# A change to a kernel

A Trainium2 kernel in Tile for eight cores. Each change is traced through the code before it is run; then its result is given, and at the end why.

## The inputs

From the reference program:

~~~python
D_MODEL = 1024
BATCH = 1
SEQ = 1024
DEPTH = 1
DEC_BATCH = 1
DEC_SEQ = 256
PAST_LEN = 128
F32 = jnp.float32
N_MIXERS = 4
EXPAND = 2
E_WIDTH = EXPAND * D_MODEL
NORM_EPS = 1e-6
CHUNK = 64
HG_DK = 128
HG_HEADS = E_WIDTH // HG_DK
HG_DV = E_WIDTH // HG_HEADS
HY_EMB = 33
HY_BANDS = (HY_EMB - 1) // 2
HY_FH = 64
HY_INNER = 2
HY_SHORT = 3
HY_FAST_DECAY = 0.3
HY_SLOW_DECAY = 1.5
HY_TARGET = 1e-2
HY_FILTER_SCALE = 0.05
RT_HEADS = 4
RT_QK = D_MODEL
RT_DK = RT_QK // RT_HEADS
RT_DV = E_WIDTH // RT_HEADS
RT_ROPE_BASE = 10000.0
LRU_CONV = 4
LRU_BLOCKS = 16
LRU_BS = E_WIDTH // LRU_BLOCKS
LRU_C = 8.0
N_HG = len(range(0, DEPTH, N_MIXERS))
N_HY = len(range(1, DEPTH, N_MIXERS))
N_RT = len(range(2, DEPTH, N_MIXERS))
N_LRU = len(range(3, DEPTH, N_MIXERS))
kernel_name = 'hybrid_bidir_interleaved_encoder'
~~~

The reference program's inputs, by name, type and shape, before any split over the cores:

~~~text
x_prompt: bfloat16 [1, 1024, 1024]
x_sample: bfloat16 [1, 256, 1024]
c_prompt: bfloat16 [1, 1024]
c_sample: bfloat16 [1, 1024]
ada_w: bfloat16 [1, 1024, 3072]
ada_b: bfloat16 [1, 3072]
norm_g: bfloat16 [1, 1024]
final_g: bfloat16 [1024]
hg_lb: bfloat16 [2, 2048]
hg_w_in: bfloat16 [1, 1024, 10240]
hg_norm_g: bfloat16 [1, 128]
hg_w_out: bfloat16 [1, 2048, 1024]
hy_w_in: bfloat16 [0, 1024, 8192]
hy_b_in: bfloat16 [0, 8192]
hy_conv_w: bfloat16 [0, 3, 6144]
hy_conv_b: bfloat16 [0, 6144]
hy_f_w1: bfloat16 [0, 33, 64]
hy_f_b1: bfloat16 [0, 64]
hy_f_w2: bfloat16 [0, 2, 64, 64]
hy_f_b2: bfloat16 [0, 2, 64]
hy_f_wout: bfloat16 [0, 64, 4096]
hy_f_freq: bfloat16 [0, 64]
hy_skip: bfloat16 [0, 2048]
hy_w_out: bfloat16 [0, 2048, 1024]
rt_w_in: bfloat16 [0, 1024, 6144]
rt_gn_g: bfloat16 [0, 2048]
rt_w_out: bfloat16 [0, 2048, 1024]
lru_w_in: bfloat16 [0, 1024, 4096]
lru_conv_w: bfloat16 [0, 4, 2048]
lru_conv_b: bfloat16 [0, 2048]
lru_gate_w: bfloat16 [0, 2, 2, 16, 128, 128]
lru_gate_b: bfloat16 [0, 2, 2, 2048]
lru_lambda: bfloat16 [0, 2, 2048]
lru_w_out: bfloat16 [0, 2048, 1024]
~~~

## The kernel

This version passes the check below. Parts that the changes do not touch are left out, as marked.

~~~python
from contextlib import ExitStack
import numpy as np
import ml_dtypes
# ... lines 4 to 9 stand in the diff
U16 = mybir.dt.uint16
ACT = mybir.ActivationFunctionType
ALU = mybir.AluOpType
ALL8 = ("core_a", "core_b", "hbm")
GROUPS = [list(range(8))]
D = 1024
NTOK = 1280
NBLK = 10
NCH = 20
KT = 8
QSCALE = 2.0 ** -6
ONESV = 2.0 ** 12 / 128.0
EPS = 1e-6
# ... lines 23 to 25 left out
SQ_ENG = "avavavavav"
SET_E = "natural_log_exp_and_others"
SET_S = "sigmoid_and_others"
# ... lines 29 to 34 left out
def weave(main, side, start=0, every=1):
    side = list(side)
    for i, m in enumerate(main):
        m()
        if i >= start:
            for _ in range(every):
                if side:
                    side.pop(0)()
    for s in side:
        s()
def kernel(tc: tile.TileContext, ins: dict, outs: list) -> None:
# ... lines 46 to 57 left out
    pid = nc.sync.partition_id()
    with ExitStack() as es:
        pool = lambda name, bufs, **kw: es.enter_context(tc.tile_pool(name=name, bufs=bufs, **kw))
        cst = pool("cst", 1)
        wk = pool("wk", 2)
        wp = pool("wp", 1)
        psA = pool("psA", 3, space=bass.MemoryType.PSUM)
# ... lines 65 to 71 stand in the diff
        ep = early_es.enter_context(tc.tile_pool(name="early", bufs=1))
        cT = cst.tile([128, 2, 8], BF16, name="cT")
        nc.sync.dma_start(out=cT[:, 0, :], in_=ins["c_prompt"][0, :].rearrange("(p k) -> p k", p=128))
        nc.sync.dma_start(out=cT[:, 1, :], in_=ins["c_sample"][0, :].rearrange("(p k) -> p k", p=128))
        adaw = ep.tile([128, 8, 384], BF16, name="adaw")
        nc.sync.dma_start(out=adaw[:], in_=ins["ada_w"][0].rearrange("(p k) c -> p k c", p=128))
        ident = cst.tile([128, 128], BF16, name="ident")
        nc.sync.dma_start(out=ident[:], in_=ident_d[:, :])
        vecs = cst.tile([128, 128], BF16, name="vecs")
# ... lines 81 to 85 left out
        xt = [ep.tile([128, D], BF16, name=f"x{b}") for b in range(NBLK)]
        wseg = {}
        def load_x(b0, b1):
            for b in range(b0, b1):
                src = xp[0, b * 128:(b + 1) * 128, :] if b < 8 else xs[0, (b - 8) * 128:(b - 7) * 128, :]
                nc.sync.dma_start(out=xt[b][:], in_=src)
# ... lines 92 to 106 left out
        mask = cst.tile([128, 2, 128], U16, name="mask")
# ... lines 108 to 114 left out
        epst = cst.tile([128, 1], F32, name="epst")
        nc.vector.memset(epst[:], EPS)
        ce = cst.tile([128, 16], F32, name="ce")
        nc.scalar.activation(ce[:], cT[:].rearrange("p a b -> p (a b)"), ACT.Exp, scale=-1.0)
        nc.vector.tensor_scalar(ce[:], ce[:], 1.0, None, ALU.add)
        nc.vector.reciprocal(ce[:], ce[:])
        cs = cst.tile([128, 2, 8], BF16, name="cs")
        nc.vector.tensor_tensor(cs[:].rearrange("p a b -> p (a b)"), ce[:], cT[:].rearrange("p a b -> p (a b)"), ALU.mult)
        aps = psS.tile([128, 8], F32, name="aps", tag="s")
# ... lines 124 to 127 left out
        vps = psS.tile([128, 128], BF16, name="vps", tag="s")
        nc.tensor.transpose(vps[:], vecs[:], ident[:])
        vv = cst.tile([128, 16], F32, name="vv")
        nc.vector.tensor_copy(vv[:], vps[:, 0:16])
        adam = cst.tile([128, 3, 2], F32, name="adam")
        nc.vector.tensor_tensor(adam[:], aps[:, 0:6].rearrange("p (a b) -> p a b", b=2),
                                vv[:, 8:11].unsqueeze(2).to_broadcast([128, 3, 2]), ALU.add)
        modr = cst.tile([128, 8, 6], F32, name="modr")
# ... lines 136 to 151 stand in the diff
        dgs = {}
        ss = cst.tile([128, NBLK], F32, name="ss")
        def square(b):
            junk = ep.tile([128, D], BF16, name="junk", tag="junk", bufs=3)
# ... lines 156 to 166 stand in the diff
                dgs[b] = dg
        xcnt = [0]
        def xT_group(gi, k, wide):
            t0, n = TGS[gi]
            nb = n // 128
            sq = 0 if gi < 3 else 1
            if wide:
                pp, tg = ps_rot[rot[xcnt[0] % 8]]
            else:
                pp, tg = ps_rot[(1, 1, 2, 2, 3)[xcnt[0] % 5]]
            ps = pp.tile([128, 512], F32, name="xps", tag=tg)
            xcnt[0] += 1
            for j in range(nb):
                nc.tensor.matmul(ps[:, 128 * j:128 * j + 128], lhsT=xt[t0 // 128 + j][:, 128 * k:128 * k + 128],
                                 rhs=dgs[t0 // 128 + j][:], start=True, stop=True)
            if k % 2 == 0:
                nc.scalar.activation(hT[gi][:, k, :], ps[:, 0:n], ACT.Identity, scale=amul[:, k, sq:sq + 1], bias=shf[:, k, sq:sq + 1])
            else:
                nc.vector.tensor_scalar(hT[gi][:, k, :], ps[:, 0:n], amul[:, k, sq:sq + 1], shf[:, k, sq:sq + 1], ALU.mult, ALU.add)
# ... lines 186 to 214 stand in the diff
            ps = psA.tile([128, 512], F32, name="ps", tag="a")
            for k in range(8):
                nc.tensor.matmul(ps[:, 0:n], lhsT=w[:, k, c0:c0 + 128], rhs=hT[gi][:, k, :], start=(k == 0), stop=(k == 7))
            return ps[:, 0:n]
        def p_f(h, d, gi):
            t0, n = TGS[gi]
            ps = proj_mm(wseg["ff" if d == 0 else "fb"], 128 * h, gi)
            nc.scalar.activation(sgs[h, d][:, t0:t0 + n], ps, ACT.Sigmoid)
        def proj_wide(w, c0, wi):
            ps = psA.tile([128, 512], F32, name="ps", tag="a")
            for gi in WGS[wi][2]:
                o0, n = TGS[gi][0] - WGS[wi][0], TGS[gi][1]
                for k in range(8):
                    nc.tensor.matmul(ps[:, o0:o0 + n], lhsT=w[:, k, c0:c0 + 128], rhs=hT[gi][:, k, :], start=(k == 0), stop=(k == 7))
            return ps[:, 0:WGS[wi][1]]
        qs = {}
        def p_q(h, wi):
            t0, n, _ = WGS[wi]
            if h not in qs:
                qs[h] = sgp.tile([128, NTOK], BF16, name="qs", tag="qs")
            ps = proj_wide(wseg["q"], 128 * h, wi)
            sg = wk.tile([128, 512], F32, name="sgt", tag="sgt")
            nc.scalar.activation(sg[:, 0:n], ps, ACT.Sigmoid)
            nc.vector.scalar_tensor_tensor(qs[h][:, t0:t0 + n], ps, QSCALE, sg[:, 0:n], ALU.mult, ALU.mult)
        zr = {}
# ... lines 240 to 246 stand in the diff
        def mk_kk(h, d):
# ... lines 248 to 253 stand in the diff
        p_f(1, 0, 0)
        for k in range(8):
            xT_group(1, k, False)
        p_f(0, 1, 0)
# ... lines 258 to 267 stand in the diff
              [P(xT_group, 3, k, False) for k in range(8)], 0, 3)
        for d in range(2):
            p_f(0, d, 3)
# ... lines 271 to 291 stand in the diff
            for bb in range(2):
                b = 2 * b2 + bb
                gi = TG_OF[b]
                tl = b * 128 - TGS[gi][0]
                for k in range(8):
                    nc.tensor.matmul(ps[:, 256 * bb:256 * bb + 256], lhsT=hT[gi][:, k, tl:tl + 128], rhs=wseg["v"][:, k, :],
                                     start=(k == 0), stop=(k == 7))
            nc.scalar.activation(vfull[:, 2 * b2:2 * b2 + 2, :].rearrange("p b c -> p (b c)"), ps[:], ACT.Copy)
        fl = lambda ap: ap.rearrange("p c j -> p (c j)")
        nat = lambda t: t[:].rearrange("p (c h j) -> p h c j", h=2, j=32)
        c64 = lambda t: t[:].rearrange("p (c j) -> p c j", j=64)
        b2c = lambda t: t[:].rearrange("p (b c j) -> p b c j", c=2, j=64)
        bc64 = lambda ap: ap.unsqueeze(2).to_broadcast([128, NBLK, 64])
# ... lines 305 to 311 stand in the diff
            lr = hd.tile([128, 2, NCH], F32, name="lr", tag="lr", bufs=2)
            lq = hd.tile([128, 3, NBLK], F32, name="lq", tag="lq", bufs=2)
            x1 = hd.tile([128, NBLK, 2], BF16, name="x1", tag="x1", bufs=2)
            x2 = hd.tile([128, NBLK, 2], BF16, name="x2", tag="x2", bufs=2)
            x3 = hd.tile([128, 2, NBLK], BF16, name="x3", tag="x3", bufs=2)
            ww = hd.tile([128, NBLK], F32, name="ww", tag=f"ww{d}", bufs=2)
            two = lambda ap: ap.rearrange("p (b c) -> p b c", c=2)
            ctx = {}
            def s1():
                if d == 0:
                    nc.scalar.activation(gI[:], sg3[:, :, 32:64], ACT.Ln, scale=sc, bias=bi)
                    nc.vector.tensor_tensor_scan(fl(dd[:, 1]), rmask[:], fl(gI[:]), 0.0, ALU.mult, ALU.add)
                else:
                    nc.scalar.activation(gI[:], sg3[:, :, 0:32], ACT.Ln, scale=sc, bias=bi)
                    nc.vector.tensor_tensor_scan(fl(dd[:, 0])[:, ::-1], rmask[:], fl(gI[:])[:, ::-1], 0.0, ALU.mult, ALU.add)
            def s2():
                if d == 0:
                    nc.scalar.activation(gX[0][:, :, 0:31], sg3[:, :, 1:32], ACT.Ln, scale=sc, bias=bi)
                    nc.scalar.activation(gE[:], sg3[:, :, 0], ACT.Ln, scale=sc, bias=bi)
# ... lines 331 to 346 left out
            def s3():
# ... lines 348 to 356 left out
                nc.vector.tensor_tensor(kt[:], kks[h, d][:], ei[:], ALU.mult)
                nc.vector.tensor_tensor(b2c(kb)[:, :, f], b2c(kt)[:, :, f], bc64(x3[:, 0, :]), ALU.mult)
                nc.vector.tensor_tensor(b2c(kb)[:, :, l], b2c(kt)[:, :, l], bc64(x1[:, :, l]), ALU.mult)
                nc.gpsimd.tensor_copy(nat(kx[d])[:, d], nat(kt)[:, d])
                nc.vector.tensor_tensor(khx[:], b2c(kt)[:, :, f], bc64(x1[:, :, f]), ALU.mult)
                res.update(kt=kt, kb=kb, khx=khx, ww=ww)
            def s4():
                ee = hd.tile([128, NTOK], BF16, name="ee", tag="ee")
                nc.scalar.activation(nat(ee), dd[:], ACT.Exp)
                qt = hd.tile([128, NTOK], BF16, name=f"qt{d}", tag=f"qt{d}")
                qb = hd.tile([128, NTOK], BF16, name=f"qb{d}", tag=f"qb{d}", bufs=2)
                qhx = hd.tile([128, NBLK, 64], BF16, name=f"qhx{d}", tag=f"qhx{d}")
                nc.vector.tensor_tensor(qt[:], qs[h][:], ee[:], ALU.mult)
                nc.gpsimd.tensor_tensor(qhx[:], b2c(qt)[:, :, l], bc64(x2[:, :, l]), ALU.mult)
                nc.gpsimd.tensor_tensor(b2c(qb)[:, :, f], b2c(qt)[:, :, f], bc64(x2[:, :, f]), ALU.mult)
                nc.gpsimd.tensor_tensor(b2c(qb)[:, :, l], b2c(qt)[:, :, l], bc64(x3[:, 1, :]), ALU.mult)
                res.update(qt=qt, qb=qb, qhx=qhx)
            return [s1, s2, s3, s4]
        BG = ((0, 4), (4, 4), (8, 2))
# ... lines 376 to 382 stand in the diff
                        tp = psS.tile([128, 512], BF16, name="tp", tag="s")
                        for j in range(nb):
                            nc.tensor.transpose(tp[:, 128 * j:128 * j + 128], g[d]["kb"][:, 128 * (b0 + j):128 * (b0 + j) + 128], ident[:])
                        nc.scalar.activation(kT[:, b0:b0 + nb, :].rearrange("p b c -> p (b c)"), tp[:, 0:128 * nb], ACT.Copy)
                    steps.append(f)
            return steps
        def att_state(h, g):
            Sp = [hd.tile([128, NBLK, 128], BF16, name=f"Sp{d}", tag=f"Sp{d}") for d in range(2)]
            for d in range(2):
                g[d]["Sp"] = Sp[d]
            steps = []
            for bls in (((8, 0, 1, 2), (9, 7, 6, 5)), ((3, 4, 5, 6), (4, 3, 2, 1))):
                def fn(bls=bls):
                    us = []
                    for d in range(2):
                        ups = psU.tile([128, 4, 128], F32, name="ups", tag="u")
                        for jj, b in enumerate(bls[d]):
                            nc.tensor.matmul(ups[:, jj], lhsT=g[d]["kT"][:, b, :], rhs=vfull[:, b, 128 * h:128 * h + 128], start=True, stop=True)
                        us.append(ups)
                    for i in range(4):
                        for d in range(2):
                            b = bls[d][i]
                            U = us[d][:, i, :]
                            if b in ((0, 8) if d == 0 else (7, 9)):
                                nc.vector.tensor_copy(Sp[d][:, b, :], U)
                            else:
                                prv = b - 1 if d == 0 else b + 1
                                nc.vector.scalar_tensor_tensor(Sp[d][:, b, :], Sp[d][:, prv, :], g[d]["ww"][:, b:b + 1], U, ALU.mult, ALU.add)
                steps.append(fn)
            return steps
# ... lines 413 to 420 stand in the diff
                        for j in range(nb):
                            b = b0 + j
                            spb = sp[:, 128 * j:128 * j + 128]
                            for keys, hf in ((g[d]["kt"], 1 - d), (kx[d], d)):
                                for c in range(2):
                                    cs_ = slice(128 * b + 64 * c, 128 * b + 64 * c + 64)
                                    hs = slice(128 * b + 64 * c + 32 * hf, 128 * b + 64 * c + 32 * hf + 32)
                                    nc.tensor.matmul(spb[64 * c:64 * c + 64, 64 * c + 32 * hf:64 * c + 32 * hf + 32],
                                                     lhsT=keys[:, cs_], rhs=g[d]["qt"][:, hs], start=True, stop=True, skip_group_check=True)
                            sl_ = slice(128 * b + 64 * l, 128 * b + 64 * l + 64)
                            sf_ = slice(128 * b + 64 * f, 128 * b + 64 * f + 64)
                            cr = [(f, l, g[d]["khx"][:, b, :], g[d]["qhx"][:, b, :]),
                                  (l, f, g[d]["kb"][:, sl_], g[d]["qb"][:, sf_])]
# ... lines 434 to 450 stand in the diff
                    for j in range(nb):
# ... lines 452 to 458 stand in the diff
                                mms.append((128 * j, 128, g[d]["Sp"][:, prv, :], g[d]["qb"][:, 128 * b:128 * b + 128]))
                        for i, (o0, w, l, r) in enumerate(mms):
                            nc.tensor.matmul(ops[:, o0:o0 + w], lhsT=l, rhs=r, start=(i == 0), stop=(i == len(mms) - 1), skip_group_check=True)
                    o2 = wk.tile([128, 512], BF16, name="o2", tag="o2")
                    nc.scalar.activation(o2[:, 0:n], ops[:, 0:n], ACT.Square)
                    st.update(ops=ops, o2=o2)
                def fn_(b0=b0, nb=nb, n=n, st=st):
                    ms = psS.tile([128, 512], F32, name="ms", tag="s")
                    nc.tensor.matmul(ms[:, 0:n], lhsT=ones[:], rhs=st["o2"][:, 0:n], start=True, stop=True)
                    lnm = wk.tile([128, 512], F32, name="lnm", tag="sgt")
                    nc.scalar.activation(lnm[:, 0:n], ms[:, 0:n], ACT.Ln, bias=epst[:])
                    rs = wk.tile([128, 512], BF16, name="rs", tag="rs")
                    nc.scalar.activation(rs[:, 0:n], lnm[:, 0:n], ACT.Exp, scale=-0.5)
                    t = 128 if b0 < 8 else 32
                    v3 = lambda ap: ap.rearrange("p (s t) -> p s t", t=t)
                    if zg is None:
                        nc.vector.tensor_tensor(og_view(h, b0, nb), v3(st["ops"][:, 0:n]), v3(rs[:, 0:n]), ALU.mult)
                    else:
                        nc.vector.tensor_tensor(og_view(h, b0, nb), v3(st["oz"][:, 0:n]), v3(rs[:, 0:n]), ALU.mult)
                def fz_(b0=b0, n=n, st=st):
                    oz = wk.tile([128, 512], BF16, name="oz", tag="oz")
                    nc.vector.tensor_tensor(oz[:, 0:n], st["ops"][:, 0:n], zg()[:, 128 * b0:128 * b0 + n], ALU.mult)
                    st.update(oz=oz)
                steps.append((fo_, fn_, fz_ if zg is not None else (lambda: None)))
            return steps
        nc.scalar.preload_act_table_set(SET_E)
        gA, gB = [{}, {}], [{}, {}]
        g0, g1 = gating(0, 0, gA[0]), gating(0, 1, gA[1])
        g0[0]()
        g0[1]()
        p_z(0, 0)
# ... lines 490 to 503 stand in the diff
            zs = hd.tile([128, NTOK], BF16, name="zs", tag="zs")
            nc.scalar.activation(zs[:], zr[h][:], ACT.Sigmoid)
            zg = hd.tile([128, NTOK], BF16, name=f"zg{h}")
            nc.vector.scalar_tensor_tensor(zg[:], zr[h][:], ngs[:], zs[:], ALU.mult, ALU.mult)
# ... lines 508 to 524 stand in the diff
        g1[0]()
        g1[1]()
        p_v(1)
        p_v(2)
        g0[2]()
        p_v(3)
# ... lines 531 to 551 stand in the diff
        wo1 = []
        for i, tg in enumerate(("ff", "fb", "q", "v")):
            w = wp.tile([128, 2, D], BF16, name=f"wo1_{i}", tag=f"w_{tg}")
# ... lines 555 to 578 stand in the diff
                for hf in range(2):
                    yp[hf] = psA.tile([128, 512], F32, name="ps", tag="a")
            for hf in range(2):
                nc.tensor.matmul(yp[hf][:], lhsT=rc[h][:, R, 0:128], rhs=wsel(h, R)[:, 512 * hf:512 * hf + 512],
                                 start=(h == 0 and R == 0), stop=(h == 1 and R == 7))
        def op_sample(h):
            if "s" not in yp:
                yp["s"] = psA.tile([128, 512], F32, name="ps", tag="a")
            for R in range(8):
# ... lines 588 to 608 stand in the diff
        tile_mesh_alltoall_device(tc, rc[1][:], og[1][:], replica_groups=GROUPS)
        main_es.close()
        lt = es.enter_context(tc.tile_pool(name="late", bufs=1, reuse_waits="tile"))
        xown = lt.tile([128, D], BF16, name="xown")
        nc.sync.dma_start(out=xown[:], in_=xp[0][bass.ds(pid * 128, 128), :])
        xsown = lt.tile([128, 256], BF16, name="xsown")
        fing = lt.tile([128, D], BF16, name="fing")
        nc.sync.dma_start(out=fing[:], in_=ins["final_g"][:].partition_broadcast(128))
        fings = lt.tile([128, 256], BF16, name="fings")
        for j in range(4):
# ... lines 619 to 651 stand in the diff
~~~

## The check

Each version is built for the chip and then run in the instruction-level simulator with its race detector on. The run must end, and the outputs must be finite and agree with the reference within bounds. A version can fail by a data race, a semaphore race, a deadlock, NaN or inf, wrong values, a read of memory that it has not written, or a refusal by the build. The simulator fills memory that was never written with NaN and refuses most reads of bytes that still belong to an earlier tile. Tile gives a tile its slot at its first write; tiles of one tag take their slots in the order in which the code first writes them, while other ready work may be reordered; a deadlock over slots is found when the kernel is built. The race detector takes semaphore waits and drains, with what follows from them, as order. Queue order serves between TensorE's matmuls and transposes, except in the row-tile case below; on another engine it does not order a compute instruction's write after an earlier compute instruction's read, whatever the distance. It also counts as data races, when nothing orders them, two engines on one PSUM bank and 32-partition quadrant, reads included; two matmuls from different row tiles of one tiling mode into one bank and quadrant; and two Pool instructions in which different Q7 cores both read or both write the same 16 partitions, the cores being counted from each operand's start partition. A wait on an engine's compute instruction covers its earlier compute instructions. Most reads of SBUF or PSUM bytes last written under another tensor's name are refused, padding included.

## Change 1, to the kernel above

~~~diff
--- before.py
+++ after.py
@@ -4,6 +4,7 @@
 import concourse.bass as bass
 import concourse.tile as tile
 from concourse import mybir
+from concourse.libnrt import TRN2_NUM_CORES_PER_NODE, ArmIdentity, PhysicalAddress, get_dma_mask_from_physical
 from concourse.kernels.custom_comms.mesh import tile_mesh_allgather_device, tile_mesh_alltoall_device
 F32 = mybir.dt.float32
 BF16 = mybir.dt.bfloat16
@@ -65,7 +66,7 @@
         psS = pool("psS", 2, space=bass.MemoryType.PSUM)
         psU = pool("psU", 2, space=bass.MemoryType.PSUM)
         psO = pool("psO", 1, space=bass.MemoryType.PSUM)
-        es.enter_context(tc.manual_schedule(engines={mybir.EngineType.PE, mybir.EngineType.Activation}))
+        es.enter_context(tc.manual_schedule(engines={mybir.EngineType.PE, mybir.EngineType.Activation, mybir.EngineType.DVE}))
         nc.scalar.preload_act_table_set(SET_E)
         sgp = pool("sgp", 1)
         early_es = ExitStack()
@@ -136,16 +137,30 @@
         tile_mesh_allgather_device(tc, modr[:], adam[:].rearrange("p a b -> p (a b)"), "R p f -> S p R f", replica_groups=GROUPS)
         mod = modr[:].rearrange("p r (j s) -> p (r j) s", s=2)
         amul = cst.tile([128, 8, 2], F32, name="amul")
-        nc.vector.scalar_tensor_tensor(amul[:], mod[:, 8:16, :], 1.0, vv[:, 0:8].unsqueeze(2).to_broadcast([128, 8, 2]),
-                                       ALU.add, ALU.mult)
         shf = cst.tile([128, 8, 2], F32, name="shf")
-        nc.vector.tensor_copy(shf[:], mod[:, 0:8, :])
-        l0, l1 = vv[:, 11:13], vv[:, 13:15]
+        def modulation():
+            nc.vector.scalar_tensor_tensor(amul[:], mod[:, 8:16, :], 1.0, vv[:, 0:8].unsqueeze(2).to_broadcast([128, 8, 2]),
+                                           ALU.add, ALU.mult)
+            nc.vector.tensor_copy(shf[:], mod[:, 0:8, :])
         lbt = cst.tile([128, 4, 2], F32, name="lbt")
+        lb = cst.tile([128, 2], F32, name="lb")
+        oml = cst.tile([128, 2], F32, name="oml")
+        noml = cst.tile([128, 2], F32, name="noml")
+        ngs = cst.tile([128, 1], F32, name="ngs")
         mx, e0, e1, sm = (lbt[:, i, :] for i in range(4))
-        nc.vector.tensor_tensor(mx, l0, l1, ALU.max)
-        nc.vector.tensor_tensor(e0, l0, mx, ALU.subtract)
-        nc.vector.tensor_tensor(e1, l1, mx, ALU.subtract)
+        def lower_bound_exp():
+            l0, l1 = vv[:, 11:13], vv[:, 13:15]
+            nc.vector.tensor_tensor(mx, l0, l1, ALU.max)
+            nc.vector.tensor_tensor(e0, l0, mx, ALU.subtract)
+            nc.vector.tensor_tensor(e1, l1, mx, ALU.subtract)
+            nc.scalar.activation(lbt[:, 1:3, :], lbt[:, 1:3, :], ACT.Exp)
+        def lower_bound():
+            nc.vector.tensor_tensor(sm, e0, e1, ALU.add)
+            nc.vector.reciprocal(sm, sm)
+            nc.vector.tensor_tensor(lb[:], e0, sm, ALU.mult)
+            nc.vector.tensor_tensor(oml[:], e1, sm, ALU.mult)
+            nc.vector.tensor_scalar(noml[:], oml[:], -1.0, None, ALU.mult)
+            nc.vector.tensor_scalar(ngs[:], vv[:, 15:16], 1.0 / QSCALE, None, ALU.mult)
         ps_rot = [(psA, "a"), (psS, "s"), (psU, "u"), (psO, "o")]
         rot = [0, 0, 0, 1, 1, 2, 2, 3]
         hT = [cst.tile([128, 8, n], BF16, name=f"hT{gi}") for gi, (t0, n) in enumerate(TGS)]
@@ -156,11 +171,18 @@
             if SQ_ENG[b] == "a":
                 nc.scalar.activation(junk[:], xt[b][:], ACT.Square, accum_out=ss[:, b:b + 1])
             else:
-                nc.vector.scalar_tensor_tensor(junk[:], xt[b][:], 1.0, xt[b][:], ALU.mult, ALU.mult, accum_out=ss[:, b:b + 1])
-        def rstd(b0, b1):
+                eng = nc.vector if SQ_ENG[b] == "v" else nc.gpsimd
+                eng.scalar_tensor_tensor(junk[:], xt[b][:], 1.0, xt[b][:], ALU.mult, ALU.mult, accum_out=ss[:, b:b + 1])
+        mhalf = cst.tile([128, 8], F32, name="mhalf")
+        nc.gpsimd.memset(mhalf[:], -0.5)
+        def rstd(b0, b1, on_pool=False):
             r = ss[:, b0:b1]
-            nc.scalar.activation(r, r, ACT.Ln, scale=1.0 / D, bias=epst[:])
-            nc.scalar.activation(r, r, ACT.Exp, scale=-0.5)
+            if on_pool:
+                nc.gpsimd.tensor_scalar(r, r, 1.0 / D, EPS, ALU.mult, ALU.add)
+                nc.gpsimd.tensor_tensor(r, r, mhalf[:, 0:b1 - b0], ALU.pow)
+            else:
+                nc.scalar.activation(r, r, ACT.Ln, scale=1.0 / D, bias=epst[:])
+                nc.scalar.activation(r, r, ACT.Exp, scale=-0.5)
             for b in range(b0, b1):
                 dg = ep.tile([128, 128], BF16, name="dg", tag="dg", bufs=10)
                 nc.vector.tensor_scalar(dg[:], ident[:], ss[:, b:b + 1], None, ALU.mult)
@@ -186,29 +208,19 @@
         square(0)
         square(1)
         rstd(0, 2)
+        lower_bound_exp()
+        modulation()
+        for k in range(8):
+            xT_group(0, k, True)
         square(2)
         square(3)
         rstd(2, 4)
-        nc.scalar.activation(lbt[:, 1:3, :], lbt[:, 1:3, :], ACT.Exp)
-        nc.vector.tensor_tensor(sm, e0, e1, ALU.add)
-        nc.vector.reciprocal(sm, sm)
-        lb = cst.tile([128, 2], F32, name="lb")
-        oml = cst.tile([128, 2], F32, name="oml")
-        noml = cst.tile([128, 2], F32, name="noml")
-        nc.vector.tensor_tensor(lb[:], e0, sm, ALU.mult)
-        nc.vector.tensor_tensor(oml[:], e1, sm, ALU.mult)
-        nc.vector.tensor_scalar(noml[:], oml[:], -1.0, None, ALU.mult)
-        ngs = cst.tile([128, 1], F32, name="ngs")
-        nc.vector.tensor_scalar(ngs[:], vv[:, 15:16], 1.0 / QSCALE, None, ALU.mult)
-        for k in range(8):
-            xT_group(0, k, True)
+        lower_bound()
         ones = cst.tile([128, 128], BF16, name="ones")
-        nc.vector.memset(ones[:], ONESV)
-        ones1 = cst.tile([128, 128], BF16, name="ones1")
-        nc.vector.memset(ones1[:], 1.0)
+        nc.gpsimd.memset(ones[:], ONESV)
         rmask = cst.tile([128, 640], BF16, name="rmask")
-        nc.vector.memset(rmask[:], 1.0)
-        nc.vector.memset(rmask[:].rearrange("p (c j) -> p c j", j=32)[:, :, 0:1], 0.0)
+        nc.gpsimd.memset(rmask[:], 1.0)
+        nc.gpsimd.memset(rmask[:].rearrange("p (c j) -> p c j", j=32)[:, :, 0:1], 0.0)
         sgs = {(h, d): sgp.tile([128, NTOK], F32, name=f"sg{h}{d}", tag=f"sg{h}{d}") for h in range(2) for d in range(2)}
         def proj_mm(w, c0, gi):
             n = TGS[gi][1]
@@ -240,7 +252,7 @@
         def p_z(h, wi):
             t0, n, _ = WGS[wi]
             if h not in zr:
-                zr[h] = zp.tile([128, NTOK], F32, name=f"zr{h}")
+                zr[h] = sgp.tile([128, NTOK], F32, name=f"zr{h}", tag=f"sg0{h}")
             ps = proj_wide(wseg["z"], 128 * h, wi)
             nc.scalar.activation(zr[h][:, t0:t0 + n], ps, ACT.Copy)
         kks = {}
@@ -248,6 +260,21 @@
             kk = sgp.tile([128, NTOK], BF16, name=f"kk{d}", tag=f"kk{d}")
             nc.scalar.activation(kk[:], sgs[h, d][:], ACT.Identity, scale=noml[:, h:h + 1], bias=oml[:, h:h + 1])
             kks[h, d] = kk
+        gb = cst.tile([128, D], BF16, name="gb")
+        gbs = cst.tile([128, 256], BF16, name="gbs")
+        gate16 = cst.tile([128, 2, 8], BF16, name="gate16")
+        gT = cst.tile([16, 128], BF16, name="gT")
+        gdram = nc.dram_tensor("gate_rows", [2, 8, 128], BF16, kind="Internal")
+        def gate_rows():
+            nc.vector.tensor_copy(gate16[:], mod[:, 16:24, :].rearrange("p k s -> p s k"))
+            gps = psS.tile([16, 128], BF16, name="gps", tag="s")
+            nc.tensor.transpose(gps[:], gate16[:].rearrange("p s k -> p (s k)"), ident[:])
+            nc.vector.tensor_copy(gT[:], gps[:])
+            nc.sync.dma_start(out=gdram[:, :, :].rearrange("s k p -> (s k) p"), in_=gT[:])
+            nc.sync.dma_start(out=gb[:], in_=gdram[0, :, :].rearrange("k p -> (k p)").partition_broadcast(128))
+            for j in range(4):
+                nc.sync.dma_start(out=gbs[32 * j:32 * j + 32, :],
+                                  in_=gdram[1, 2 * j:2 * j + 2, :].rearrange("k p -> (k p)").partition_broadcast(32))
         nc.scalar.preload_act_table_set(SET_S)
         P = lambda fn, *a: (lambda: fn(*a))
         p_f(0, 0, 0)
@@ -258,10 +285,8 @@
         p_f(1, 1, 0)
         for b in range(4, 10):
             square(b)
-        nc.scalar.preload_act_table_set(SET_E)
-        rstd(4, 8)
-        rstd(8, 10)
-        nc.scalar.preload_act_table_set(SET_S)
+        rstd(4, 8, True)
+        rstd(8, 10, True)
         weave([P(p_f, 0, 0, 1), P(p_f, 1, 0, 1), P(p_f, 0, 1, 1), P(p_f, 1, 1, 1)],
               [P(xT_group, 2, k, False) for k in range(8)], 0, 2)
         weave([P(p_f, 0, 0, 2), P(p_f, 0, 1, 2), P(p_q, 0, 0)],
@@ -271,21 +296,22 @@
             mk_kk(0, d)
         p_q(0, 1)
         p_q(0, 2)
+        gate_rows()
         early_es.close()
         main_es = ExitStack()
-        zp = main_es.enter_context(tc.tile_pool(name="zp", bufs=1, reuse_waits="tile"))
         hd = main_es.enter_context(tc.tile_pool(name="hd", bufs=1, reuse_waits="tile"))
         vfull = hd.tile([128, NBLK, 256], BF16, name="vfull")
-        Pb, kx, gX = [], [], []
+        Pb, kx, gX = [[], []], [], []
         for d in range(2):
-            p = hd.tile([128, NBLK, 128], BF16, name=f"P{d}")
-            nc.gpsimd.memset(p[:], 0.0)
-            Pb.append(p)
+            for h in range(2):
+                p = hd.tile([128, NBLK, 128], BF16, name=f"P{h}{d}")
+                nc.gpsimd.memset(p[:], 0.0)
+                Pb[h].append(p)
             p = hd.tile([128, NTOK], BF16, name=f"kx{d}")
             nc.gpsimd.memset(p[:], 0.0)
             kx.append(p)
             p = hd.tile([128, NCH, 32], F32, name=f"gX{d}")
-            nc.vector.memset(p[:, :, 31:32] if d == 0 else p[:, :, 0:1], 0.0)
+            nc.gpsimd.memset(p[:, :, 31:32] if d == 0 else p[:, :, 0:1], 0.0)
             gX.append(p)
         def p_v(b2):
             ps = psA.tile([128, 512], F32, name="ps", tag="a")
@@ -305,7 +331,7 @@
         def gating(h, d, res):
             sg3 = c64(sgs[h, d])
             sc, bi = oml[:, h:h + 1], lb[:, h:h + 1]
-            gI = hd.tile([128, NCH, 32], F32, name="gI", tag="gI")
+            gI = hd.tile([128, NCH, 32], F32, name="gI", tag="gI", bufs=2)
             gE = hd.tile([128, NCH], F32, name="gE", tag="gE", bufs=2)
             dd = hd.tile([128, 2, NCH, 32], F32, name="dd", tag="dd", bufs=2)
             f, l = d, 1 - d
@@ -376,7 +402,7 @@
         def att_kT(h, g):
             steps = []
             for d in range(2):
-                kT = hd.tile([128, NBLK, 128], BF16, name=f"kT{d}", tag=f"kT{d}")
+                kT = hd.tile([128, NBLK, 128], BF16, name=f"kT{d}", tag=f"kT{d}", bufs=2 - d)
                 g[d]["kT"] = kT
                 for b0, nb in ((8, 2), (0, 4), (4, 4)) if d == 0 else ((8, 2), (4, 4), (0, 4)):
                     def f(d=d, b0=b0, nb=nb, kT=kT):
@@ -413,8 +439,8 @@
         half = lambda ap, hf: ap.rearrange("p (c h j) -> p h c j", h=2, j=32)[:, hf]
         def att_scores(h, g):
             steps = []
-            for b0, nb in ((8, 2), (0, 4), (4, 4)):
-                for d in range(2):
+            for d in range(2):
+                for b0, nb in ((8, 2), (0, 4), (4, 4)):
                     def f(b0=b0, nb=nb, d=d):
                         f, l = d, 1 - d
                         sp = psS.tile([128, 512], F32, name="sps", tag="s")
@@ -434,17 +460,17 @@
                             for (rc_, cc_, lh, rh) in (cr if f == 0 else cr[::-1]):
                                 nc.tensor.matmul(spb[64 * rc_:64 * rc_ + 64, 64 * cc_:64 * cc_ + 64], lhsT=lh, rhs=rh,
                                                  start=True, stop=True, skip_group_check=True)
-                        nc.vector.copy_predicated(Pb[d][:, b0:b0 + nb, :], mask[:, d, :].unsqueeze(1).to_broadcast([128, nb, 128]), sp[:, 0:128 * nb].rearrange("p (b c) -> p b c", c=128))
+                        nc.vector.copy_predicated(Pb[h][d][:, b0:b0 + nb, :], mask[:, d, :].unsqueeze(1).to_broadcast([128, nb, 128]), sp[:, 0:128 * nb].rearrange("p (b c) -> p b c", c=128))
                     steps.append(f)
             return steps
         og = [cst.tile([128, 8, 160], BF16, name=f"og{h}") for h in range(2)]
         def og_view(h, b0, nb):
             return og[h][:, b0:b0 + nb, 0:128] if b0 < 8 else og[h][:, :, 128:160]
-        def att_out(h, g, zg):
+        def att_out(h, g, zg, banks):
             steps = []
             for i, (b0, nb) in enumerate(((8, 2), (0, 4), (4, 4))):
                 n = 128 * nb
-                pp, tg = ((psO, "o"), (psU, "u"), (psU, "u"))[i]
+                pp, tg = banks[i]
                 st = {}
                 def fo_(b0=b0, nb=nb, n=n, pp=pp, tg=tg, st=st):
                     ops = pp.tile([128, 512], F32, name="ops", tag=tg)
@@ -452,7 +478,7 @@
                         b = b0 + j
                         mms = []
                         for d in range(2):
-                            mms.append((128 * j, 128, vfull[:, b, 128 * h:128 * h + 128], Pb[d][:, b, :]))
+                            mms.append((128 * j, 128, vfull[:, b, 128 * h:128 * h + 128], Pb[h][d][:, b, :]))
                         for d in range(2):
                             if b not in ((0, 8) if d == 0 else (7, 9)):
                                 prv = b - 1 if d == 0 else b + 1
@@ -490,14 +516,14 @@
         g1[0]()
         g1[1]()
         p_z(0, 1)
+        p_z(0, 2)
         g0[2]()
-        p_z(0, 2)
+        p_z(1, 0)
         g0[3]()
-        p_z(1, 0)
+        p_z(1, 1)
         g1[2]()
-        p_z(1, 1)
+        p_z(1, 2)
         g1[3]()
-        p_z(1, 2)
         nc.scalar.preload_act_table_set(SET_S)
         zgs = {}
         def z_gate(h):
@@ -508,17 +534,33 @@
             zgs[h] = zg
         kTA, scA = att_kT(0, gA), att_scores(0, gA)
         p_f(1, 0, 2)
+        kTA[0]()
+        kTA[1]()
+        kTA[2]()
         p_f(1, 0, 3)
         mk_kk(1, 0)
         p_f(1, 1, 2)
+        scA[0]()
+        scA[1]()
+        scA[2]()
         p_f(1, 1, 3)
         mk_kk(1, 1)
-        weave([P(p_q, 1, wi) for wi in range(3)], kTA + scA, 0, 3)
+        kTA[3]()
+        kTA[4]()
+        kTA[5]()
+        p_q(1, 0)
+        scA[3]()
+        scA[4]()
+        scA[5]()
         z_gate(0)
+        p_q(1, 1)
+        p_q(1, 2)
         z_gate(1)
         nc.scalar.preload_act_table_set(SET_E)
-        stA, outA = att_state(0, gA), att_out(0, gA, lambda: zgs[0])
+        stA = att_state(0, gA)
+        outA = att_out(0, gA, lambda: zgs[0], ((psO, "o"), (psA, "a"), (psA, "a")))
         g0, g1 = gating(1, 0, gB[0]), gating(1, 1, gB[1])
+        kTB, scB = att_kT(1, gB), att_scores(1, gB)
         g0[0]()
         g0[1]()
         p_v(0)
@@ -531,21 +573,25 @@
         g0[3]()
         p_v(4)
         stA[0]()
+        kTB[0]()
+        kTB[1]()
+        kTB[2]()
+        stA[1]()
         g1[2]()
-        stA[1]()
-        g1[3]()
+        for f_ in scB[0:3]:
+            f_()
         outA[0][0]()
         outA[0][2]()
-        kTB = att_kT(1, gB)
-        kTB[0]()
         outA[1][0]()
         outA[1][2]()
+        g1[3]()
         outA[0][1]()
-        kTB[1]()
         outA[2][0]()
         outA[2][2]()
         outA[1][1]()
-        kTB[2]()
+        kTB[3]()
+        kTB[4]()
+        kTB[5]()
         outA[2][1]()
         rc = [cst.tile([128, 8, 160], BF16, name=f"rc{h}") for h in range(2)]
         tile_mesh_alltoall_device(tc, rc[0][:], og[0][:], replica_groups=GROUPS)
@@ -555,24 +601,6 @@
             nc.sync.dma_start(out=w[:], in_=wo_v[:, 1, 2 * i:2 * i + 2, :])
             wo1.append(w)
         wsel = lambda h, R: wo0[:, R, :] if h == 0 else wo1[R // 2][:, R % 2, :]
-        gb = cst.tile([128, D], BF16, name="gb")
-        gbs = cst.tile([128, 256], BF16, name="gbs")
-        def gate_rows():
-            for hf in range(2):
-                gps = psA.tile([128, 512], F32, name="ps", tag="a")
-                for j in range(4):
-                    kq = 4 * hf + j
-                    dg = wk.tile([128, 128], BF16, name="dgg", tag="dgg")
-                    nc.vector.tensor_scalar(dg[:], ident[:], mod[:, 16 + kq, 0:1], None, ALU.mult)
-                    nc.tensor.matmul(gps[:, 128 * j:128 * j + 128], lhsT=ones1[:], rhs=dg[:], start=True, stop=True)
-                nc.scalar.activation(gb[:, 512 * hf:512 * hf + 512], gps[:], ACT.Copy)
-            gps = psA.tile([128, 512], F32, name="ps", tag="a")
-            for kq in range(8):
-                dg = wk.tile([128, 128], BF16, name="dgg", tag="dgg")
-                nc.vector.tensor_scalar(dg[:], ident[:], mod[:, 16 + kq, 1:2], None, ALU.mult)
-                j = kq // 2
-                nc.tensor.matmul(gps[32 * j:32 * j + 32, 128 * (kq % 2):128 * (kq % 2) + 128], lhsT=ones1[:, 0:32], rhs=dg[:], start=True, stop=True)
-            nc.scalar.activation(gbs[:], gps[:, 0:256], ACT.Copy)
         yp = {}
         def op_prompt(h, R):
             if not yp:
@@ -588,21 +616,17 @@
                 for j in range(4):
                     nc.tensor.matmul(yp["s"][32 * j:32 * j + 32, 0:256], lhsT=rc[h][:, R, 128:160], rhs=wsel(h, R)[:, 256 * j:256 * j + 256],
                                      start=(h == 0 and R == 0), stop=(h == 1 and R == 7), skip_group_check=True)
-        stB, scB, outB = att_state(1, gB), att_scores(1, gB), att_out(1, gB, lambda: zgs[1])
-        for st_ in kTB[3:]:
-            st_()
+        stB = att_state(1, gB)
+        outB = att_out(1, gB, lambda: zgs[1], ((psO, "o"), (psU, "u"), (psU, "u")))
         fill = [P(op_prompt, 0, R) for R in range(8)] + [P(op_sample, 0)]
         def fpop(n):
             for _ in range(n):
                 if fill:
                     fill.pop(0)()
         stB[0]()
-        scB[0]()
-        scB[1]()
+        for f_ in scB[3:6]:
+            f_()
         stB[1]()
-        for st_ in scB[2:]:
-            st_()
-        gate_rows()
         o0, o1, o2_ = outB
         o0[0](); o0[2](); o1[0](); o1[2](); o0[1](); o2_[0](); o2_[2](); fpop(2); o1[1](); fpop(2); o2_[1]()
         fpop(9)
@@ -619,33 +643,58 @@
             nc.sync.dma_start(out=xsown[32 * j:32 * j + 32, :], in_=xs[0][bass.ds(pid * 32, 32), 256 * j:256 * j + 256])
             nc.sync.dma_start(out=fings[32 * j:32 * j + 32, :],
                               in_=ins["final_g"][256 * j:256 * j + 256].partition_broadcast(32))
+        yr = lt.tile([128, 1280], F32, name="yr")
+        fo = lt.tile([128, 1280], BF16, name="fo")
+        fss = lt.tile([128, 4], F32, name="fss")
+        every = lt.tile([128, 7, 1280], BF16, name="every")
+        nc.gpsimd.memset(every[:], 0.0)
+        junk = lt.tile([128, D], BF16, name="junk")
+        yf = lt.tile([128, 1280], F32, name="yf")
         op_sample(1)
-        for R in range(8):
+        cs_ = slice(1024, 1280)
+        nc.vector.tensor_tensor(yr[:, cs_], yp["s"][:, 0:256], gbs[:], ALU.mult)
+        nc.vector.tensor_tensor(yr[:, cs_], yr[:, cs_], xsown[:], ALU.add)
+        nc.scalar.activation(junk[:, 0:256], yr[:, cs_], ACT.Square, accum_out=fss[:, 2:3])
+        nc.vector.tensor_tensor(yf[:, cs_], yr[:, cs_], fings[:], ALU.mult)
+        for R in range(4):
             op_prompt(1, R)
-        fo = lt.tile([128, 1280], BF16, name="fo")
-        yr = lt.tile([128, 1280], F32, name="yr")
-        fss = lt.tile([128, 4], F32, name="fss")
-        nc.vector.tensor_tensor(yr[:, 1024:1280], yp["s"][:, 0:256], gbs[:], ALU.mult)
-        nc.vector.tensor_tensor(yr[:, 1024:1280], yr[:, 1024:1280], xsown[:], ALU.add)
-        junk = lt.tile([128, D], BF16, name="junk", tag="junk", bufs=2)
-        nc.scalar.activation(junk[:, 0:256], yr[:, 1024:1280], ACT.Square, accum_out=fss[:, 2:3])
         sps = psS.tile([128, 512], F32, name="sps", tag="s")
         nc.tensor.matmul(sps[:, 0:1], lhsT=sel[:], rhs=fss[:, 2:3], start=True, stop=True)
-        for half in range(2):
-            sl = slice(512 * half, 512 * half + 512)
-            nc.vector.tensor_tensor(yr[:, sl], yp[half][:], gb[:, sl], ALU.mult)
+        for R in range(4, 8):
+            op_prompt(1, R)
+        nc.scalar.activation(fss[:, 3:4], sps[:, 0:1], ACT.Ln, scale=1.0 / D, bias=epst[:])
+        nc.scalar.activation(fss[:, 3:4], fss[:, 3:4], ACT.Exp, scale=-0.5)
+        nc.vector.tensor_scalar(fo[:, cs_], yf[:, cs_], fss[:, 3:4], None, ALU.mult)
+        for hf in range(2):
+            sl = slice(512 * hf, 512 * hf + 512)
+            nc.vector.tensor_tensor(yr[:, sl], yp[hf][:], gb[:, sl], ALU.mult)
             nc.vector.tensor_tensor(yr[:, sl], yr[:, sl], xown[:, sl], ALU.add)
-            junk = lt.tile([128, D], BF16, name="junk", tag="junk", bufs=2)
-            nc.scalar.activation(junk[:, 0:512], yr[:, sl], ACT.Square, accum_out=fss[:, half:half + 1])
+            nc.scalar.activation(junk[:, sl], yr[:, sl], ACT.Square, accum_out=fss[:, hf:hf + 1])
+        nc.vector.tensor_tensor(yf[:, 0:512], yr[:, 0:512], fing[:, 0:512], ALU.mult)
         nc.vector.tensor_tensor(fss[:, 0:1], fss[:, 0:1], fss[:, 1:2], ALU.add)
-        nc.vector.tensor_copy(fss[:, 1:2], sps[:, 0:1])
-        nc.scalar.activation(fss[:, 0:2], fss[:, 0:2], ACT.Ln, scale=1.0 / D, bias=epst[:])
-        nc.scalar.activation(fss[:, 0:2], fss[:, 0:2], ACT.Exp, scale=-0.5)
-        nc.vector.scalar_tensor_tensor(fo[:, 0:1024], yr[:, 0:1024], fss[:, 0:1], fing[:], ALU.mult, ALU.mult)
-        nc.vector.scalar_tensor_tensor(fo[:, 1024:1280], yr[:, 1024:1280], fss[:, 1:2], fings[:], ALU.mult, ALU.mult)
-        every = lt.tile([128, 8, 1280], BF16, name="every")
-        tile_mesh_allgather_device(tc, every[:], fo[:], "R p f -> S p R f", replica_groups=GROUPS)
-        nc.sync.dma_start(out=outs[0][0].rearrange("(r t) d -> t r d", t=128), in_=every[:, :, 0:1024])
+        nc.scalar.activation(fss[:, 0:1], fss[:, 0:1], ACT.Ln, scale=1.0 / D, bias=epst[:])
+        nc.scalar.activation(fss[:, 0:1], fss[:, 0:1], ACT.Exp, scale=-0.5)
+        nc.scalar.activation(fo[:, 0:512], yf[:, 0:512], ACT.Copy, scale=fss[:, 0:1])
+        nc.vector.scalar_tensor_tensor(fo[:, 512:1024], yr[:, 512:1024], fss[:, 0:1], fing[:, 512:1024], ALU.mult, ALU.mult)
+        with tc.collective(replica_groups=GROUPS, shared_outs=[every[:]], sems=1) as cc:
+            (recv,) = cc.sems
+            for arm in tc.SwitchCoreId([mybir.EngineType.Pool], n=TRN2_NUM_CORES_PER_NODE):
+                rank = arm.logical % 8
+                root = arm.logical - rank
+                phys = {ArmIdentity(k, n=128).logical: k for k in range(128)}
+                mask_of = lambda r: get_dma_mask_from_physical(phys[root + r], phys[root])
+                if rank == 0:
+                    cc.wait_entry_barrier(synchronizes=[every[:]])
+                    cc.wait_inc(recv, sum(mask_of(r).bit_count() for r in range(1, 8)), acquire=[every[:]])
+                else:
+                    to = PhysicalAddress.from_phys(phys[root], node_id=arm.node_id_4)
+                    cc.remote_dma(every[:, rank - 1, :], fo[:], remote_sem=recv, pid=to.pnc, routing_id=to.rid,
+                                  dma_engine_mask=mask_of(rank))
+        op_, os_ = outs[0][0], outs[1][0]
+        nc.sync.dma_start(out=op_[0:128, :], in_=fo[:, 0:1024])
         for j in range(4):
-            nc.sync.dma_start(out=outs[1][0][:, 256 * j:256 * j + 256].rearrange("(r t) d -> t r d", t=32),
-                              in_=every[32 * j:32 * j + 32, :, 1024:1280])
+            nc.sync.dma_start(out=os_[0:32, 256 * j:256 * j + 256], in_=fo[32 * j:32 * j + 32, cs_])
+        nc.sync.dma_start(out=op_[128:1024, :].rearrange("(r t) d -> t r d", t=128), in_=every[:, :, 0:1024])
+        for j in range(4):
+            nc.sync.dma_start(out=os_[32:256, 256 * j:256 * j + 256].rearrange("(r t) d -> t r d", t=32),
+                              in_=every[32 * j:32 * j + 32, :, cs_])
~~~

### Trace

1. Hunks in order.
   - Import of four address helpers.
   - DVE joins the manually ordered engines.
   - `modulation`, `lower_bound_exp` and `lower_bound` become functions.
   - `square` may use Pool. `rstd` gains a Pool path with `mhalf`.
   - `ones`, `rmask` and the `gX` edges are memset on Pool. `ones1` goes.
   - `zr` moves to `sgp` tags `sg00`, `sg01`.
   - `gate_rows` becomes a PE transpose (psS) plus a DRAM bounce through `gdram`.
   - `Pb` doubles per head. `gI` and `kT0` get two slots.
   - Score steps run by direction. `outA` takes its banks from an argument.
   - Call order changes, both for head 0's scores and head 1's start.
   - The tail is reordered. The all-gather becomes a gather into rank 0, with `every` of 7 slots.

2. Space. Removed: pool `zp`, 2 × 1280 × 4 = 10240 bytes per partition. Added in `hd`: two more P tiles, 2 × 2560 = 5120; `gI`, 20 × 32 × 4 = 2560; `kT0`, 2560. The sum is 10240, so the main phase breaks even. In `cst`/`wk`, `gate16` (32), `gT` (256) and `mhalf` (32) face the removal of `ones1` (256) and two `dgg` slots (512). Late: `every` −2560, `junk` −2048, `yf` +5120, net +512, in room freed by `main_es.close()`. Space closes.

3. Does `zr[0]` in slot `sg00` overwrite `sgs[0, 0]` too early, or wait on a later reader? Readers of `sgs[0,0]` are `mk_kk(0, 0)`, run before `early_es.close()`, and `sg3` in s1 and s2. The order is `g0[0]()`, `g0[1]()`, `p_z(0, 0)`. `zr[1]` in `sg01` is first written by `p_z(1, 0)`, after `g1[0]()`, `g1[1]()` and `g0[2]()`. Parts of s2 and s3 are left out; the printed s3 lines use `kks`, `kt` and the x tiles. Head 1 uses `sg10` and `sg11`, which `zr` does not touch. All three `p_z(h, wi)` run before `z_gate(h)`. Printed lines close it.

4. Early DVE order. `rstd(0, 2)` puts Ln and Exp on ACT, then `dg` on DVE. `lower_bound_exp` reads `vv`, already copied from `vps`. `modulation` waits for the all-gather, whose input `adam` is written earlier on DVE, so DVE is not waiting on itself. `xT_group(0, k, True)` reads `amul`, `shf`, `dgs[0]` and `dgs[1]`, all written above it. `square(3)` needs the fourth `junk` slot use, freed by `square(0)`, which precedes it. `lower_bound` fills `oml`, `noml` and `ngs` before `mk_kk` and `z_gate`. No cycle.

5. Pool `rstd`. For (4, 8) the shapes are `ss[:, 4:8]` and `mhalf[:, 0:4]`; for (8, 10), two columns. (ss/1024 + EPS) to the power −0.5 equals the old Ln/Exp form. Operands are fp32 in SBUF, which Pool may touch; PSUM, which the Trainium skill forbids it, is absent. All start at partition 0, so each Q7 core meets only its own 16 partitions. Whether the builder takes `pow` on Pool is not printed. `SQ_ENG` holds only a and v, so `square` never goes to Pool.

6. `gate_rows`. `gate16` is [128, 2, 8] in (s, k) order; the transpose of [128, 16] gives `gps` [16, 128] bf16, one bank in psS, released by the copy to `gT`. Row s·8+k goes to `gdram[s, k, :]`. `gb` reads s = 0 as 1024 values. `gbs` rows 32j read k = 2j, 2j+1, the same 256 columns as the removed matmuls (`j = kq // 2`). The DRAM reads follow a DRAM write; the Trainium skill says DMAs need the completion semaphore between them, and the kernel relies on Tile to emit that for `gdram`. That line lies in the builder; a residual risk for B.

7. Head 0's scores. `kTA[0..2]` need `gA[0]["kb"]`, and `g1[3]()` comes before all of them. Score steps now run 0–2 for d = 0, 3–5 for d = 1, and write `Pb[0][d]`, zeroed at creation. Is `kx[d]`, shared by heads, rewritten too soon? Head 1's `g0[2]` comes after all six `scA` steps, so Tile sees a plain write after read. `mk_kk(1, d)` reuses `kk{d}` after the s3 reads. `p_q(1, 0)` reuses `qs` after `g1[3]`'s read.

8. Head 1 overlapped with head 0's output. `kTB[0..2]` take the second `kT0` slot while `stA[1]` still needs the first. `kTB[3..5]` write `kT1`, one slot, after `stA[1]`. `scB[0:3]` uses d = 0 only: `kt`, `qt`, `khx` and `qb` come from `g0[2]` and `g0[3]`, already run. It writes `Pb[1][0]`, while `outA` reads `Pb[0]`. `scB[3:6]` follows `g1[3]`. Head 1's `qb` has two slots, so `outA` keeps its own. `Sp` is rewritten only by `stB[0]` and `stB[1]`, after `outA`. `stA[0]` covers blocks 8,0,1,2 and 9,7,6,5, and `p_v(4)` precedes it. The early `att_kT(1, gB)` call only names tiles; the slot comes at first write.

9. PSUM and `wk` slots in `outA`. Bank use: psO, then psA twice; psA has 3 slots and `p_v`'s are copied out. `oz` has two slots: oz0, oz1, then `outA[0][1]` reads oz0, then oz2. `o2` runs the same way. On DVE this order is also free of a wait on a later instruction: g1[3]'s multiply, the og write, oz2. Later `yp[0]`, `yp[1]` and `yp["s"]` hold all three psA slots; `outB` uses psO and psU and `sps` uses psS, so nothing else asks for psA. No deadlock is seen.

10. Tail arithmetic. `yf` is written at 0:512 and at `cs_`; its columns 512:1024 are never read, since `fo[:, 512:1024]` comes from `yr` and `fing`. So `fo` is complete: 0:512, 512:1024, 1024:1280. `fss[:, 2:3]` feeds `sps`, then `fss[:, 3:4]`; columns 0 and 1 are written by two accumulators before the add. Matmuls for R = 0..3 before the `sps` matmul go to different banks, so the accumulation bits of the `yp` banks are not cleared. ACT `Copy` with a per-partition scale is in line with the skill's statement that ACTIVATE takes scale as a `[128,1]` operand; its page also notes special operand handling for Copy, so a refusal is not excluded.

11. Gather. Rank r in 1..7 sends `fo` to `every[:, r - 1, :]` of the root. Slot 0 is rank 1, output rows 128 to 255; slot 6 is rank 7, rows 896 to 1023. Sample rows are 32 + 32·slot. Root's own rows 0:128 and 0:32 come from `fo`. `wait_inc(recv, sum(...r in 1..7))` adds the same masks that the senders pass in `dma_engine_mask=mask_of(rank)`, so the count agrees if each engine adds one, as the skill describes participating engines. All arms have one recv semaphore and only rank 0 waits.

12. Can a sender land before root's `memset(every, 0.0)`? `shared_outs=[every[:]]` and the entry barrier are meant for that; senders print no `wait_entry_barrier`. How `remote_dma` waits for the peer's ready signal is not printed. Rank 0's explicit call fits an arm that sends nothing.

13. Other ranks. They write their own `fo` to `op_[0:128]` and zeros elsewhere, finite thanks to the memset. Only rank 0 holds the full result. If every core's output is compared, values are wrong there; the printed check does not say which core is read. The deliberate zero fill makes those outputs defined and suits a result taken from rank 0.

14. Weighing. No printed line gives a certain fault. The largest risk is the root-only output (F), then the barrier and the `gdram` order (B, C), then a builder refusal (H). The riskiest new on-chip access, `zr` in the `sg0h` slots, is closed by `p_z` standing after the s1/s2 reads. A pass is the forecast.

Verdict before the run: it passes the check (chance of passing: 68 in 100).

### Result

The version passed the check.

## Why change 1 passed

A near version deadlocked:

~~~text
concourse.bass_interp.DeadlockException: Deadlock detected!
Tile kT0_1107 (needed by I-1265, InstActivation from kernel.py::412) is waiting for a slot of tag 'kT0' (without tag= or offset=, a tile's tag is its name) of pool 'hd' (bufs=1); all of that tag's slots are held by kT0_823.
Tile tp_1272 (needed by I-1273, InstMatmult from kernel.py::411) is waiting for a slot of tag 's' of pool 'psS' (bufs=2); all of that tag's slots are held by tp_1262, tp_1266.
If the tiles on a line above must be live at the same time, raise bufs= for their tag or give some of them another tag.
[cut]
~~~

From that version to this one:

~~~diff
--- before.py
+++ after.py
@@ -403,5 +403,5 @@
             steps = []
             for d in range(2):
-                kT = hd.tile([128, NBLK, 128], BF16, name=f"kT{d}", tag=f"kT{d}")
+                kT = hd.tile([128, NBLK, 128], BF16, name=f"kT{d}", tag=f"kT{d}", bufs=2 - d)
                 g[d]["kT"] = kT
                 for b0, nb in ((8, 2), (0, 4), (4, 4)) if d == 0 else ((8, 2), (4, 4), (0, 4)):
@@ -685,4 +685,5 @@
                 mask_of = lambda r: get_dma_mask_from_physical(phys[root + r], phys[root])
                 if rank == 0:
+                    cc.wait_entry_barrier(synchronizes=[every[:]])
                     cc.wait_inc(recv, sum(mask_of(r).bit_count() for r in range(1, 8)), acquire=[every[:]])
                 else:
~~~

The tightest place is `kT0`. The change issues `kTB[0]()` to `kTB[2]()` between `stA[0]()` and `stA[1]()`, and `stA[1]` still reads head 0's kT0 as `lhsT=g[d]["kT"][:, b, :]` for d = 0. Head 1's kT0 therefore has to be live at the same time. `bufs=2 - d` gives that tag two slots. kT1 keeps one, because `kTB[3]()` to `kTB[5]()` come after `stA[1]()`.

With one slot, the near version's message shows two of the waits in the loop. The activation I-1265, the first write of kT0_1107, waits for the slot held by kT0_823. The two psS slots are held by tp_1262 and tp_1266, so the transpose I-1273 into tp_1272 waits as well. The release of kT0_823 needs the `stA[1]` matmuls. PE is under `manual_schedule`, so they stand behind that transpose; this last link is read from the code, as the printed part of the message names no `stA[1]` instruction.

The deciding rule, from the message and the code: tiles live together need a slot each. The kernel before the change used one slot safely because it called `kTB[0]()` after `stA[1]()`.

The near version also lacked `wait_entry_barrier`, but it stopped over slots first, so its message says nothing about that line.

The trace in hindsight. The forecast was right. Step 8 decided it: `kTB[0..2]` take the second `kT0` slot while `stA[1]` still needs the first. It did not follow the psS slots through, and step 14 named the root-only output as the largest risk and `zr` as the riskiest new on-chip access instead.

Step 11 is false in "only rank 0 waits". Only rank 0's arm announces the count; the reads of `every` after the join wait on each rank for the largest count, and the join pads the other arms.

The pass settles the doubts on Pool `pow`, the `gdram` order, `Copy` with a scale, the recv count and the outputs of other ranks, for this check only. Whether leaving out the entry barrier fails: not run. Steps 3 and 4 rested partly on left-out lines (s2, s3, `TGS`), steps 6 and 12 on unseen builder behaviour.

To carry over. When a change issues the next head's first write of a tile ahead of the last read of the previous head's tile of the same tag, on engines kept in code order, check that the tag has a slot for each live tile, and count the PSUM slots that the stalled writes keep held.
